# A change to a kernel

A Trainium2 kernel in raw Bass. Each change is traced through the code before it is run; then its result is given, and at the end why.

## The inputs

From the reference program:

~~~python
D_MODEL = 1024
BATCH = 1
SEQ = 512
DEPTH = 1
GRID_W = 64
CTX_LEN = 256
N_BRANCH = 4
MIX_WIDTH = D_MODEL // N_BRANCH
POOL_WINDOWS = (2, 4, 8, 16)
POOL_GROUPS = len(POOL_WINDOWS)
FNET_GROUPS = 4
HYENA_ORDER = 2
HYENA_BANDS = 16
HYENA_POS_DIM = 1 + 2 * HYENA_BANDS
HYENA_FILTER_HIDDEN = 64
HYENA_DECAY_TARGET = 1e-2
HYENA_FAST_DECAY = 0.3
HYENA_SLOW_DECAY = 1.5
HYENA_DECAY_SHIFT = 0.05
SHORT_CONV = 3
NA_HEAD_DIM = 64
NA_HEADS = MIX_WIDTH // NA_HEAD_DIM
NA_WIN_H = 8
NA_WIN_W = 16
FFN_HIDDEN = 2816
EPS = 1e-6
NEG_INF = -1e30
POOL_OFF = 0
FNET_OFF = POOL_OFF + MIX_WIDTH
HYENA_OFF = FNET_OFF + MIX_WIDTH
NA_OFF = HYENA_OFF + 3 * MIX_WIDTH
GATE_OFF = NA_OFF + 3 * MIX_WIDTH
IN_WIDTH = GATE_OFF + N_BRANCH * D_MODEL
N_MIXERS = 2
N_META = 16
FOX_HEADS = 16
FOX_HEAD_DIM = D_MODEL // FOX_HEADS
FOX_Q_BLOCK = 128
HGRN_EXPAND = 128
HGRN_HEADS = D_MODEL // HGRN_EXPAND
HGRN_DK = HGRN_EXPAND
HGRN_DV = D_MODEL // HGRN_HEADS
HGRN_CHUNK = 64
def setup_inputs(seed=0):
    out = dict(first_inputs(seed))
    for name, value in second_inputs(seed + 1).items():
        if name != "x":
            out[name + "_2"] = value
    return out
def setup_inputs(seed=0):
    import zlib
    import numpy as np
    out = dict(_drawn_inputs(seed))
    spreads = {}
    factors = {'ctx': 3.453,
     'b_mod': 4.329,
     'norm1_g': 8.0,
     'norm2_g': 7.646,
     'pool_scale': 8.0,
     'hyena_conv_b': 8.0,
     'hyena_filt_w1': 5.405,
     'hyena_filt_b1': 8.0,
     'hyena_filt_w2': 5.805,
     'hyena_filt_b2': 8.0,
     'hyena_filt_w3': 5.415,
     'hyena_filt_b3': 8.0,
     'hyena_freq': 8.0,
     'na_rpb': 8.0,
     'ffn_conv_b': 8.0,
     'attn_norm_2': 8.0,
     'ffn_norm_2': 3.906,
     'final_norm_2': 2.888,
     'fox_q_norm_2': 8.0,
     'fox_k_norm_2': 8.0}
    for name, (base, spread) in spreads.items():
        noise = np.random.default_rng([zlib.crc32(name.encode()), seed]).standard_normal(out[name].shape)
        drawn = base * np.exp(spread * noise) if base else spread * noise
        out[name] = jnp.asarray(drawn.astype(out[name].dtype))
    for name, factor in factors.items():
        out[name] = (out[name] * factor).astype(out[name].dtype)
    return out
~~~

## The kernel

This version passes the check below. Parts that the changes do not touch are left out, as marked.

~~~python
import math
import numpy as np
import concourse.bass as bass
from concourse import mybir
from concourse.alu_op_type import AluOpType as ALU
F32 = mybir.dt.float32
F32R = mybir.dt.float32r
ACT = mybir.ActivationFunctionType
AX = mybir.AxisListType
L = 512
NT = 528
D = 1024
# ... lines 13 to 24 left out
VOFF = {}
NV = 0
for _name, _n in VEC:
    VOFF[_name] = NV
# ... lines 29 to 34 left out
class Queue:
    def __init__(self, sem):
        self.sem, self.items, self.last = sem, [], None
    def put(self, fn, after=(), chain=True, sem=None, amount=1):
        waits = [t for t in after if t is not None]
        if chain and self.last is not None:
            waits.append(self.last)
        for t in waits:
            t.used = True
        tok = Tok(fn, waits, sem or self.sem, amount)
# ... lines 45 to 65 left out
def build(nc, A, out):
    U8 = 1024
    base = (nc.sbuf_base + 31) // 32 * 32
    def sbt(name, shape, dt, off):
        return nc.alloc_sbuf_tensor_at(name, shape, dt, offset=base + off)
    PS = nc.alloc_psum_tensor("PS", [128, 4096], F32)
    def bank(b, n=512, p0=0, p1=128, off=0):
        return PS[p0:p1, b * 512 + off:b * 512 + off + n]
    def sem(name):
        return nc.alloc_semaphore(name)
    PE, V, S, G, SP = (Queue(sem(n)) for n in ("s_pe", "s_dve", "s_act", "s_pool", "s_sp"))
    def mm(o, l, r, start, stop, after=()):
        NPE[0] += 2 if l.dtype == F32 else 1
        return PE.put(lambda e: e.matmul(o, l, r, start=start, stop=stop), after, chain=False)
    def tr(o, i, ident, after=()):
        NPE[0] += 1
        return PE.put(lambda e: e.transpose(o, i, ident), after, chain=False)
    def act(o, i, f, after=(), bias=None, scale=1.0, accum=None):
        kw = {} if bias is None else {"bias": bias}
        if accum is not None:
            kw["accum_out"] = accum
        return S.put(lambda e: e.activation(o, i, f, scale=scale, **kw), after)
    def tt(o, a, b, op, after=(), q=None):
        return (q or V).put(lambda e: e.tensor_tensor(o, a, b, op), after)
    def ts(o, a, s1, s2, op0, op1=None, after=(), q=None):
        if op1 is None:
            return (q or V).put(lambda e: e.tensor_scalar(o, a, s1, None, op0), after)
        return (q or V).put(lambda e: e.tensor_scalar(o, a, s1, s2, op0, op1), after)
    def stt(o, a, s, b, op0, op1, after=()):
        return V.put(lambda e: e.scalar_tensor_tensor(o, a, s, b, op0, op1), after)
    def cp(o, a, after=(), q=None):
        return (q or V).put(lambda e: e.tensor_copy(o, a), after)
    def rcp(o, a, after=()):
        return V.put(lambda e: e.reciprocal(o, a), after)
    def rmax(o, a, after=(), negate=False):
        return V.put(lambda e: e.tensor_reduce(o, a, AX.X, ALU.max, negate=negate), after)
    def memset(q, o, v, after=()):
        return q.put(lambda e: e.memset(o, v), after)
    nload = [0]
    def load(dst, src, after=(), q=None):
        nload[0] += 1
        s = sem(f"ld{nload[0]}")
        return (q or SP).put(lambda e: e.dma_start(dst, src), after, chain=False, sem=s, amount=16)
    VT = sbt("VT", [128, NV], F32, 0)
    ID = sbt("ID", [128, 128], F32, 1024 + 128)
    ONE = sbt("ONE", [128, 128], F32, 1664)
    MASK = sbt("MASK", [128, 128], F32, 2176)
    MODT = sbt("MODT", [128, 96], F32, 2688)
    SM = sbt("SM", [128, 256], F32, 3072)
    CACT = sbt("CACT", [128, 16], F32, 4096)
    CTMP = sbt("CTMP", [128, 16], F32, 4160)
    RST = sbt("RST", [128, 528], F32, 4224)
    FIX = 6400
    assert NV * 4 <= 1152
    WS = sbt("WS", [128, 3, 2048], F32, FIX)
    WH = sbt("WH", [128, 2, 2048], F32R, FIX + 24 * U8)
    WL = sbt("WL", [128, 2, 2048], F32R, FIX + 40 * U8)
    XO = FIX + 56 * U8
    XH = sbt("XH", [128, 8, NT], F32R, XO)
    XL = sbt("XL", [128, 8, NT], F32R, XO + 16896)
    SQ = sbt("SQ", [128, 8, NT], F32, XO + 16896)
    ZO = XO + 33792
    HH = sbt("HH", [128, 22, L], F32R, ZO)
    HL = sbt("HL", [128, 22, L], F32R, ZO + 45056)
    X = sbt("X", [128, 8, L], F32, ZO + 90112)
    TO = ZO + 90112 + 16384
    T = [sbt(f"T{i}", [128, L], F32, TO + 2048 * i) for i in range(3)]
    assert base + TO + 3 * 2048 <= nc.sbuf_usable_end, (base + TO + 6144, nc.sbuf_usable_end)
    def vec(name, i=0, p0=0, p1=128):
        c = VOFF[name] + i
        return VT[p0:p1, c:c + 1]
    A1, AC, A2, AF, QG, MOD1 = 0, 8, 16, 24, 32, 40
    t_vec = load(VT[:, :], A["vecs"])
    t_id = load(ID[:, :], A["ident"])
    t_mask = load(MASK[:, :], A["causal"])
    t_one = memset(G, ONE[:, :], 1.0)
    w_in = A["w_in"].rearrange("(k p) n -> p k n", p=128)
    w_mod = A["w_mod"].rearrange("(k p) n -> p k n", p=128)
# ... lines 144 to 149 left out
    u_in = A["ffn_w_in"].rearrange("(k p) n -> p k n", p=128)
    u_out = A["ffn_w_out"].rearrange("(k p) n -> p k n", p=128)
    chunks = []
    def cols(w, c, n, raw=False, k0=0, k1=8):
        chunks.append((raw, k1 - k0, n, [(0, w[:, k0:k1, c:c + n])]))
    for i in range(8):
# ... lines 156 to 166 stand in the diff
    for f in range(22):
        chunks.append((False, 8, 256, [(0, w_up[:, :, 128 * f:128 * f + 128]),
                                       (128, w_up[:, :, 2816 + 128 * f:2816 + 128 * f + 128])]))
    for m in range(8):
        for h in range(2):
            cols(w_dn, 128 * m, 128, k0=11 * h, k1=11 * h + 11)
    for i in range(16):
        cols(f_in, 256 * i, 256)
    cols(f_in, 4096, 16)
    for i in range(4):
        cols(f_out, 256 * i, 256)
    for f in range(22):
        chunks.append((False, 8, 256, [(0, u_in[:, :, 128 * f:128 * f + 128]),
                                       (128, u_in[:, :, 2816 + 128 * f:2816 + 128 * f + 128])]))
    for m in range(8):
        for h in range(2):
            cols(u_out, 128 * m, 128, k0=11 * h, k1=11 * h + 11)
    s_ws = [[sem(f"s_ws{i}_{j}") for j in range(2)] for i in range(3)]
    class Stream:
        def __init__(self):
            self.at = -1
# ... lines 188 to 190 left out
            self.left = {}
# ... lines 192 to 195 left out
        def loads(self):
            while self.loaded < len(chunks):
                j = self.loaded
                if j >= 3 and j - 3 not in self.left:
                    return
                raw, nk, n, parts = chunks[j]
                after = self.left[j - 3] if j >= 3 else []
                view = WS[:, j % 3, 0:nk * n].rearrange("p (k n) -> p k n", k=nk)
                toks = []
                for x, (c, src) in enumerate(parts):
                    w = src.shape[2]
                    dst = view[:, :, c:c + w]
                    toks.append(SP.put(lambda e, dst=dst, src=src: e.dma_start(dst, src), after, chain=False,
                                       sem=s_ws[j % 3][x], amount=16))
                self.landed[j] = toks
                self.loaded += 1
        def convert(self, j):
            raw, nk, n, parts = chunks[j]
            if raw or j in self.conv:
# ... lines 215 to 219 left out
            src = WS[:, j % 3, 0:size]
            h = act(WH[:, q % 2, 0:size], src, ACT.Copy, after=[*self.landed[j], old])
            lo = tt(WL[:, q % 2, 0:size], src, WH[:, q % 2, 0:size].bitcast(F32), ALU.subtract, after=[h, old])
            self.conv[j] = (h, lo, q)
            self.left[j] = [h, lo]
            self.nconv += 1
        def next(self):
# ... lines 227 to 233 stand in the diff
            self.loads()
            self.convert(j)
            if j + 1 < len(chunks):
                if j + 1 in self.landed:
                    self.convert(j + 1)
            self.loads()
            raw, nk, n, parts = chunks[j]
            if raw:
                v = WS[:, j % 3, 0:nk * n].rearrange("p (k n) -> p k n", k=nk)
                return v, None, self.landed[j]
            s = self.place[j]
            vh = WH[:, s, 0:nk * n].rearrange("p (k n) -> p k n", k=nk)
            vl = WL[:, s, 0:nk * n].rearrange("p (k n) -> p k n", k=nk)
# ... lines 247 to 252 stand in the diff
        free[b] = []
        return r
    def nextbank(banks=(0, 1, 2)):
        ring[0] += 1
        return banks[ring[0] % len(banks)]
    def prod(o, terms, after=(), first=True, last=True):
        n = len(terms)
        for i, (lh, ll, rh, rl) in enumerate(terms):
            t = mm(o, lh, rh, first and i == 0, False, after if i == 0 else ())
            t = mm(o, lh, rl, False, False)
            t = mm(o, ll, rh, False, last and i == n - 1)
        return t
    def prod32(o, terms, after=()):
        n = len(terms)
        for i, (l, r) in enumerate(terms):
            t = mm(o, l, r, i == 0, i == n - 1, after if i == 0 else ())
        return t
    def split(hi, lo, full, after=()):
# ... lines 271 to 301 stand in the diff
    cc0 = VOFF["cc"]
    s = act(CACT[:, :], VT[:, cc0:cc0 + 16], ACT.Silu, after=[t_vec])
    t_cact = s
    CA = CACT[:, :].rearrange("p (j k) -> p j k", j=2)
    MT = MODT[:, :].rearrange("p (m j) -> p m j", j=2)
    MODB = 7
    t_mod = {}
    def modchunk(i):
        w, _, ready = W.next()
        fr = take(MODB)
        for m in range(2):
            for k in range(8):
                t = mm(bank(MODB, 2, off=2 * (2 * i + m)), w[:, k, 128 * m:128 * m + 128], CA[:, :, k],
                       k == 0, k == 7, [*ready, t_cact, *fr] if k == 0 else ())
        for m in range(2):
            mb = 2 * i + m
            v = ts(MODT[:, 2 * mb:2 * mb + 2], bank(MODB, 2, off=2 * mb), vec("b_mod", mb), None, ALU.add,
# ... lines 319 to 324 stand in the diff
    KR = zone("KR", [128, 4, L], F32, 0)
    KI = zone("KI", [128, 4, L], F32, 8)
    FC = zone("FC", [128, 4, 1024], F32, 16)
    FH = zone("FH", [128, 4, 2, L], F32, 32)
    FP = zone("FP", [128, 4, L], F32, 48)
    FM = zone("FM", [128, 4, L], F32, 56)
# ... lines 331 to 336 left out
    FK = zone("FK", [64, L], F32, 77)
    FS1 = zone("FS1", [65, L], F32, 79)
    FAB = zone("FAB", [128, 2, L], F32, 81)
    FN = zone("FN", [128, 2, 256], F32, 85)
    l_ft = load(FT[:, :], A["feats"])
    l_w1 = load(FW1[:, :], A["filt_w1"])
# ... lines 343 to 350 stand in the diff
        ts(FK[:, :], FA[:, :], 1.0 / TWO_PI, MAGIC, ALU.mult, ALU.add)
        ts(FK[:, :], FK[:, :], -MAGIC, None, ALU.add)
        for c in (C1, C2, C3):
            stt(FA[:, :], FK[:, :], -c, FA[:, :], ALU.mult, ALU.add)
        c = ts(FA[:, :], FA[:, :], 3.1415925, -3.1415925, ALU.min, ALU.max)
# ... lines 356 to 366 stand in the diff
    for p in range(4):
        for o in range(2):
            b = nextbank()
            t = mm(bank(b), FS1[:, 128 * p:128 * p + 128], FW3[:, 512 * o:512 * o + 512], True, True,
                   [s2, one_row, l_w3, *take(b)])
            hv = FH[:, p, o, :]
            v = tt(hv.rearrange("p (d c) -> p d c", d=2), bank(b).rearrange("p (d c) -> p d c", d=2),
                   FD[:, p, :].unsqueeze(1).broadcast_to([128, 2, 256]), ALU.mult, after=[t, l_fd])
# ... lines 375 to 382 stand in the diff
        c = stt(FN[:, o, :], FN[:, o, :], EPS, bank(absb[o], 256, off=256), ALU.add, ALU.add)
        c = rcp(FN[:, o, :], FN[:, o, :])
        free[absb[o]] = [c]
    hm = {}
    for p in range(4):
        for o in range(2):
# ... lines 389 to 411 stand in the diff
        v = tt(SM[:, col:col + 8], SM[:, col:col + 8], VT[:, g1:g1 + 8], ALU.mult)
    t_a1 = v
    def scal(col):
        return lambda k: SM[:, col + k:col + k + 1]
    def vecs(name):
        return lambda k: vec(name, k)
    def modcol(part, j=0):
# ... lines 419 to 430 stand in the diff
    def terms_t(w, wl, tok, XX=(XH, XL)):
        return [(XX[0][:, k, tok[0]:tok[1]], XX[1][:, k, tok[0]:tok[1]], w[:, k, :], wl[:, k, :])
                for k in range(8)]
    def flat(x):
        return [t for y in x for t in y]
# ... lines 436 to 438 left out
    PU = zone("PU", [128, 2, NT], F32, 47.75)
    FU = zone("FU", [128, 2, L], F32, 43.75)
    HV = zone("HV", [128, 6, L], F32, 52)
    Q1 = zone("Q1", [128, 2, L], F32, 64)
    K1 = zone("K1", [128, 2, L], F32, 68)
# ... lines 444 to 451 stand in the diff
        stt(dst[:, 1:L], src[:, 0:L - 1], w[0], dst[:, 1:L], ALU.mult, ALU.add, [a])
        return stt(dst[:, 0:L - 1], src[:, 1:L], w[2], dst[:, 0:L - 1], ALU.mult, ALU.add)
    pj = {}
# ... lines 455 to 463 stand in the diff
                    pj["fnet", m] = v = act(FU[:, m, :], bank(b), ACT.Copy, [t, t_z])
                elif i < 5:
                    c = 2 * (i - 2) + m
                    pj["hy", c] = v = conv3(HV[:, c, :], bank(b), [vec("conv_w", 6 * x + c) for x in range(3)],
                                            vec("conv_b", c), [t, t_fpe])
                elif i == 5:
                    pj["q", m] = v = act(Q1[:, m, :], bank(b), ACT.Copy, [t], scale=0.125)
                else:
                    pj["k", m] = v = act(K1[:, m, :], bank(b), ACT.Copy, [t])
                free[b] = [v]
            if i == 6:
                for m in range(2):
                    b = nextbank()
                    t = prod(bank(b, 256), terms(w, wl, 128 * m, tok=(0, 256), XX=(HCH, HCL)),
                             [*ready, *flat(cn), *take(b)])
                    pj["kc", m] = v = act(KC[:, m, :], bank(b, 256), ACT.Copy, [t])
                    free[b] = [v]
        else:
            for c in range(4):
                b = nextbank()
                t = prod(bank(b, 256), terms_t(w, wl, (128 * c, 128 * c + 128)), [*ready, *take(b)])
                pj["v", c] = v = act(V1[:, c, :], bank(b, 256), ACT.Copy, [t])
                free[b] = [v]
            for c in range(2):
                b = nextbank()
# ... lines 489 to 500 stand in the diff
    CLS = zone("CLS", [128, 4, 1024], F32, 24)
    CC = zone("CC", [128, 256], F32, 110.25)
    AB = zone("AB", [128, 4, 2, 256], F32, 88)
    l_cls = load(CLS[:, :, :], A["four_l"].rearrange("(k p) n -> p k n", p=128), [t_pe_proj], G)
    l_cc = load(CC[:, :], A["four_c"], [t_pe_proj], G)
    ab = {}
    for tb in range(4):
        b = nextbank()
        fr = take(b)
        for fb in range(2):
            t = mm(bank(b, 256, off=256 * fb), FU[:, fb, 128 * tb:128 * tb + 128], CC[:, :], True, True,
                   [l_cc, pj["fnet", 0], pj["fnet", 1], *fr])
        ab[tb] = v = cp(AB[:, tb, :, :].rearrange("p f n -> p (f n)"), bank(b), [t, pj["fnet", 1]])
        free[b] = [v]
    ysplit = {}
    for fb in range(2):
        b = nextbank()
        t = prod32(bank(b), [(AB[:, tb, fb, 128 * x:128 * x + 128], CLS[:, tb, 512 * x:512 * x + 512])
                             for tb in range(4) for x in range(2)], [l_cls, ab[3], *take(b)])
        v = cp(T[0][:, :], bank(b), [t])
        free[b] = [v]
# ... lines 522 to 530 left out
    P2 = zone("P2", [128, 2, NT], F32, 24)
    P4 = zone("P4", [128, 2, NT], F32, 28.5)
    P8 = zone("P8", [128, NT], F32, 33)
# ... lines 534 to 536 left out
    l_cnt = load(CNT[:, :, :], A["inv_cnt"], [t_pe_proj], G)
    l_pw = load(PW[:, :, :], A["pool_wd"], [t_pe_proj], G)
    for m in range(2):
        v = tt(P2[:, m, 1:528], PU[:, m, 0:527], PU[:, m, 1:528], ALU.add, [pj["pool", 0], pj["pool", 1], t_fn, m2])
    for m in range(2):
        tt(P4[:, m, 2:527], P2[:, m, 1:526], P2[:, m, 3:528], ALU.add)
    tt(P8[:, 4:525], P4[:, 1, 2:523], P4[:, 1, 6:527], ALU.add)
    tt(PR[64:128, 1, :], P8[64:128, 4:516], P8[64:128, 12:524], ALU.add)
# ... lines 545 to 553 left out
        free[b] = [c]
# ... lines 555 to 658 left out
    def na_scores(n):
# ... lines 660 to 663 left out
        fr = [*take(b), *take(b + 1), pj["q", h // 2], pj["k", h // 2], pj["kc", h // 2]]
        mm(bank(b), q, K1[a0:a1, h // 2, :], True, True, fr)
        return mm(bank(b + 1, 256), q, KC[a0:a1, h // 2, :], True, True)
    def na_soften(n, t):
# ... lines 668 to 672 left out
        v = tt(tile[:, 0:512], bank(b), BM[:, h, s0:s0 + 512], ALU.add, [t, t_bm, old, t_hs[0]])
        c = cp(tile[:, 512:768], bank(b + 1, 256))
        free[b] = [c]
        free[b + 1] = [c]
        return softmax(tile, 768, AT[:, n % 4, :], None, [])
    def na_pt(n, p):
        fr = [*take(2), *take(3), p]
        for c in range(6):
            t = tr(PS[:, 1024 + 128 * c:1152 + 128 * c], NTP[n % 3][:, 128 * c:128 * c + 128], ID[:, :], fr)
        pe_tr[n] = t
        s = act(NPT[n % 2][:, :, :].rearrange("p c q -> p (c q)"), PS[:, 1024:1792], ACT.Copy,
                [t, pv_last.get(n - 2)])
        free[2] = free[3] = [s]
        return s
    def na_values(n, ready):
# ... lines 688 to 690 left out
        fr = [ready, *take(b), *[pj["v", c] for c in range(4)], pj["vc", 1]]
        for c in range(6):
            v = V1[:, c, 64 * h:64 * h + 64] if c < 4 else VC[:, c - 4, 64 * h:64 * h + 64]
            t = mm(PS[a0:a1, 512 * b + 128 * i:512 * b + 128 * i + 128], v, NPT[n % 2][:, c, :], c == 0, c == 5,
                   fr if c == 0 else ())
        pv_last[n] = t
    def na_finish(n):
# ... lines 698 to 700 left out
        c = act(T[m][:, :], bank(6 + m), ACT.Copy, [pv_last[n], *t_hs])
        free[6 + m] = [c]
        split(YH[:, 6 + m, :], YL[:, 6 + m, :], T[m][:, :], [c])
    attention(16, na_scores, na_soften, None, na_pt, na_values, na_finish)
    t_y = [S.last, V.last]
    t_na_pe = PE.last
    mark("gates and branches")
    GT = [zone("GT0", [128, 8, L], F32, 0), zone("GT1", [128, 8, L], F32, 48)]
    MGH = zone("MGH", [128, 8, L], F32R, 16)
# ... lines 710 to 716 stand in the diff
        for b4 in range(4):
            w, wl, ready = W.next()
            for m in range(2):
                b = nextbank(allb)
# ... lines 721 to 726 stand in the diff
                b = nextbank(allb)
                t = prod(bank(b), [(w[:, 2 * b4 + x, 128 * m:128 * m + 128], wl[:, 2 * b4 + x, 128 * m:128 * m + 128],
                                    YH[:, 2 * b4 + x, :], YL[:, 2 * b4 + x, :]) for x in range(2)],
                         [*ready, *t_y, *take(b)])
                gg = g[:, 2 * b4 + m, :]
                v = tt(gg if b4 else T[m][:, :], gg, bank(b), ALU.mult, [t, tg[b4, m], *mg[-2:]])
                free[b] = [v]
                if b4:
# ... lines 735 to 740 stand in the diff
    x1 = []
    for i in range(4):
        w, wl, ready = W.next()
        for m in range(2):
            b = nextbank(allb)
            k = 2 * i + m
            t = prod(bank(b), terms(w, wl, 128 * m, XX=(MGH, MGL)), [*ready, *mg, *take(b)])
            v = stt(X[:, k, :], bank(b), modcol(2)(k), X[:, k, :], ALU.mult, ALU.add, [t, l_x2])
            free[b] = [v]
# ... lines 750 to 766 stand in the diff
                          vec("fconv_b", f), [ts_[1], *out[-4:]])
                s = act(f1, T[0][:, :], ACT.Silu, [c, *out[-4:]])
                v = tt(f1, f1, bank(bs[0]), ALU.mult, [s, ts_[0]])
                free[bs[1]] = [c]
                free[bs[0]] = [v]
            else:
                s = act(f1, bank(bs[0]), ACT.Silu, [ts_[0], *out[-4:]])
                v = tt(f1, f1, bank(bs[1]), ALU.mult, [s, ts_[1]])
                free[bs[0]] = [s]
                free[bs[1]] = [v]
            out += split(HH[:, f, :], HL[:, f, :], f1, [v])
        return out
    def ffn_down(hid, gate, after):
        res = []
        for k in range(8):
            b = nextbank(allb)
            fr = take(b)
            for h in range(2):
                w, wl, ready = W.next()
                t = prod(bank(b), terms(w, wl, 0, XX=(HH, HL), nk=11, k0=11 * h), [*ready, *hid, *fr],
                         first=h == 0, last=h == 1)
            if gate is None:
                v = tt(X[:, k, :], X[:, k, :], bank(b), ALU.add, [t])
            else:
                v = stt(X[:, k, :], bank(b), gate(k), X[:, k, :], ALU.mult, ALU.add, [t])
            free[b] = [v]
            res.append([v])
        return res
    META = sbt("META", [128, 8, 16], F32, ZO + 110 * U8 + 256)
    l_meta = load(META[:, :, :], A["metaT"].rearrange("(k p) n -> p k n", p=128), [t_bm], G)
    mark("up1")
# ... lines 798 to 808 stand in the diff
    VF = zone("VF", [128, 5, 1024], F32, 32.5)
    FG = zone("FG", [128, 8, L], F32, 52.5)
    NCK = [zone(f"NCK{i}", [128, NT], F32, 68.5 + 2.125 * i) for i in range(2)]
    FTP = [zone(f"FTP{i}", [128, NT], F32, 72.75 + 2.125 * i) for i in range(3)]
    FPT = [zone(f"FPT{i}", [128, 5, 128], F32, 79.25 + 2.5 * i) for i in range(2)]
    CT = zone("CT", [16, NT], F32, 84.25)
# ... lines 815 to 817 left out
    FB = zone("FB", [16, NT], F32, 79.25)
    FE = zone("FE", [16, NT], F32, 81.5)
    FO = zone("FO", [16, NT], F32, 72.75)
    KQ = zone("KQ", [16, NT], F32, 74.875)
    BT = sbt("BT", [128, 4, 4], F32, ZO + 110 * U8 + 768)
    t_dn = PE.last
    l_e16 = load(E16[:, :, :], A["e16"], [t_dn], G)
    l_e2 = load(E2[:, :, :], A["e2"], [t_dn], G)
    qg = ts(SM[:, QG:QG + 1], vec("q_g"), 0.125, None, ALU.mult)
    fox_k = {}
    SQQ = [FTP[2], zone("SQQ1", [128, NT], F32, 81.75)]
    def headnorm(dst, w0, n, sums, gain, last, ncol):
        s = act(KQ[:, 0:ncol], sums, ACT.Sqrt, [last, t_eps], bias=SM[0:16, 255:256], scale=1.0 / 64)
        r = rcp(KQ[:, 0:ncol], KQ[:, 0:ncol], [s])
        for m in range(8):
            if ncol == L:
                b = nextbank((0, 1, 2))
                o = bank(b)
                fr = take(b)
                t = mm(o, E2[:, m, :], KQ[:, 0:L], True, True, [r, l_e2, *fr])
            else:
                b = 3 if m % 2 else 1
                fr = [*take(b), *take(b + 1)]
                o = PS[:, 512 * b + 496:512 * b + 1024]
                mm(PS[:, 512 * b + 496:512 * b + 512], E2[:, m, :], KQ[:, 0:16], True, True, [r, l_e2, *fr])
                t = mm(bank(b + 1), E2[:, m, :], KQ[:, 16:NT], True, True)
            v = stt(dst[:, m, :], dst[:, m, :], gain, o, ALU.mult, ALU.mult, [t])
            if ncol == L:
                free[b] = [v]
            else:
                free[b] = free[b + 1] = [v]
        return v
    sq_free = [None, None]
    for i in range(4):
# ... lines 852 to 859 stand in the diff
            tq = sq_free[m] = mm(bank(7, p1=16), E16[:, mb, :], SQQ[m][:, 0:L], mb == 0, mb == 7,
                                 [s, l_e16, *take(7)])
    tqn = headnorm(QT, 0, L, bank(7, p1=16), SM[:, QG:QG + 1], tq, L)
    free[7] = [tqn]
    for i in range(4):
        w, wl, ready = W.next()
        for m in range(2):
            mb = 2 * i + m
            b = 3 if m % 2 else 1
            fr = [*take(b), *take(b + 1)]
            t = prod(PS[:, 512 * b + 496:512 * b + 512], terms(w, wl, 128 * m, tok=(0, 16)), [*ready, *flat(meta), *fr])
            t = prod(bank(b + 1), terms(w, wl, 128 * m, tok=(16, NT)))
            full = PS[:, 512 * b + 496:512 * b + 1024]
            c = act(KT[:, mb, :], full, ACT.Copy, [t, t_dn])
            s = act(SQQ[m][:, :], full, ACT.Square, [t, sq_free[m]])
            free[b] = free[b + 1] = [s]
            fr = [*take(6), *take(7)] if mb == 0 else []
            mm(PS[0:16, 512 * 6 + 496:512 * 7], E16[:, mb, :], SQQ[m][:, 0:16], mb == 0, mb == 7, [s, *fr])
            tk = sq_free[m] = mm(bank(7, p1=16), E16[:, mb, :], SQQ[m][:, 16:NT], mb == 0, mb == 7)
    tkn = headnorm(KT, 0, NT, PS[0:16, 512 * 6 + 496:512 * 8], vec("k_g"), tk, NT)
    free[6] = free[7] = [tkn]
    mark("fox v,g,f")
    tv = []
    for i in range(4):
        w, wl, ready = W.next()
        for c in range(5):
            n = 128 if c < 4 else 16
            b = nextbank((0, 1, 2, 3))
            t = prod(bank(b, 256, p1=n), terms_t(w, wl, (128 * c, 128 * c + n)), [*ready, *take(b)])
            tv.append(act(VF[0:n, c, 256 * i:256 * i + 256], bank(b, 256, p1=n), ACT.Copy, [t]))
            free[b] = [tv[-1]]
    tgt = []
    for i in range(4):
        w, wl, ready = W.next()
        for m in range(2):
            b = nextbank((0, 1, 2, 3))
            t = prod(bank(b), terms(w, wl, 128 * m, tok=(16, NT)), [*ready, *take(b)])
            s = act(FG[:, 2 * i + m, :], bank(b), ACT.Sigmoid, [t])
            free[b] = [s]
            tgt.append(s)
    w, wl, ready = W.next()
    fr = [*take(4), *take(5)]
    t = prod(PS[0:16, 512 * 4 + 496:512 * 5], terms(w, wl, 0, n=16, tok=(0, 16)), [*ready, *fr])
    t = prod(bank(5, p1=16), terms(w, wl, 0, n=16, tok=(16, NT)))
    ffull = PS[0:16, 512 * 4 + 496:512 * 6]
    v = ts(FB[:, :], ffull, vec("fox_b", 0, 0, 16), None, ALU.add, after=[t])
    free[4] = free[5] = [v]
# ... lines 907 to 912 left out
    fr = take(0)
# ... lines 914 to 916 left out
    free[0] = [t_cq]
# ... lines 918 to 927 left out
        fr = [*take(0), *take(1)]
# ... lines 929 to 931 left out
        free[0] = free[1] = [s]
# ... lines 933 to 941 left out
        fr = [*take(b), *take(b + 1), tqn, tkn]
        mm(PS[:, 512 * b + 496:512 * b + 512], q, KT[a0:a1, h // 2, 0:16], True, True, fr)
        return mm(bank(b + 1, w), q, KT[a0:a1, h // 2, 16:16 + w], True, True)
    def fx_soften(n, t):
# ... lines 946 to 950 left out
        free[2] = free[3] = [v]
        if i == 3:
            prev_h[h] = v
        v = tt(tile[:, w - 128:w], tile[:, w - 128:w], MASK[:, :], ALU.add, [t_mask])
        return softmax(tile, w, BT[:, n % 4, :], None, [])
    def fx_pt(n, p):
        h, i = units[n]
        fr = [*take(4), *take(5), p]
        for c in range(i + 1):
            t = tr(bank(4, 128, off=128 * c), FTP[n % 3][:, 128 * c:128 * c + 128], ID[:, :], fr)
        w = 128 * (i + 1)
        t = tr(bank(5, 128, p1=16), FTP[n % 3][:, w:w + 16], ID[:, :], fr)
        pe_tr[n] = t
        old = pv_last.get(n - 2)
        act(FPT[n % 2][:, 0:i + 1, :].rearrange("p c q -> p (c q)"), bank(4, w), ACT.Copy, [t, old])
        s = act(FPT[n % 2][0:16, 4, :], bank(5, 128, p1=16), ACT.Copy, [t, old])
        free[4] = free[5] = [s]
        return s
    def fx_values(n, ready):
# ... lines 970 to 972 left out
        fr = [ready, *take(b), *tv]
        o = PS[a0:a1, 512 * b + 128 * i:512 * b + 128 * i + 128]
        for c in range(i + 1):
            mm(o, VF[:, c, 64 * h:64 * h + 64], FPT[n % 2][:, c, :], c == 0, False, fr if c == 0 else ())
        pv_last[n] = mm(o, VF[0:16, i + 1, 64 * h:64 * h + 64], FPT[n % 2][0:16, 4, :], False, True)
    t_xo = []
    def fx_finish(n):
# ... lines 980 to 983 left out
        v = tt(T[m % 2][:, :], bank(6 + m % 2), FG[:, m, :], ALU.mult, [pv_last[n], tgt[m], *t_xo[-4:]])
        free[6 + m % 2] = [v]
        t_xo.extend(split(XH[:, m, 16:NT], XL[:, m, 16:NT], T[m % 2][:, :], [v, t_last_proj]))
    attention(64, fx_scores, fx_soften, None, fx_pt, fx_values, fx_finish)
    mark("fox out")
    x3 = []
    for i in range(4):
        w, wl, ready = W.next()
        for m in range(2):
            b = nextbank(allb)
            k = 2 * i + m
            t = prod(bank(b), terms(w, wl, 128 * m, tok=(16, NT)), [*ready, *t_xo, *take(b)])
            v = tt(X[:, k, :], X[:, k, :], bank(b), ALU.add, [t])
            free[b] = [v]
# ... lines 998 to 1011 stand in the diff
    totals = {}
    queues = (PE, V, S, G, SP)
    for t in outs:
        t.used = True
    for q in queues:
        q.count(totals)
    end = [(t.sem, t.value) for t in outs]
    with nc.Block() as block:
        @block.tensor
        def _(e):
            PE.emit(e)
        @block.vector
        def _(e):
            V.emit(e)
        @block.scalar
        def _(e):
            S.emit(e)
        @block.gpsimd
        def _(e):
            G.emit(e)
        @block.sync
        def _(e):
# ... lines 1034 to 1036 left out
def constants():
# ... lines 1038 to 1041 left out
    dft = np.concatenate([np.cos(ang), np.sin(ang)], 1)
# ... lines 1043 to 1058 left out
    tt = np.arange(L)
    inv = np.zeros((128, 2, L))
    for g, win in enumerate((2, 4, 8, 16)):
        lo = np.clip(tt - win // 2, 0, L)
        hi = np.clip(tt - win // 2 + win, 0, L)
        inv[64 * (g % 2):64 * (g % 2) + 64, g // 2, :] = 1.0 / (hi - lo)
    col = np.arange(64)
    c0 = np.clip(col - 8, 0, 48)
# ... lines 1067 to 1083 left out
def pack(x):
    A = {}
    vecs = np.zeros((128, NV), np.float32)
    def put(name, a):
        vecs[:a.shape[0], VOFF[name]:VOFF[name] + a.shape[1]] = a
    def cols(a):
        return a.reshape(-1, 128).T
# ... lines 1091 to 1152 left out
~~~

## The check

Each version is built for the chip and then run in the instruction-level simulator with its race detector on. The run must end, and the outputs must be finite and agree with the reference within bounds. A version can fail by a data race, a semaphore race, a deadlock, NaN or inf, wrong values, a read of memory that it has not written, or a refusal by the build. The simulator fills memory that was never written with NaN and refuses most reads of bytes that still belong to an earlier tile. The race detector takes semaphore waits and drains, with what follows from them, as order. Queue order serves between TensorE's matmuls and transposes, except in the row-tile case below; on another engine it does not order a compute instruction's write after an earlier compute instruction's read, whatever the distance. It also counts as data races, when nothing orders them, two engines on one PSUM bank and 32-partition quadrant, reads included; two matmuls from different row tiles of one tiling mode into one bank and quadrant; and two Pool instructions in which different Q7 cores both read or both write the same 16 partitions, the cores being counted from each operand's start partition. A wait on an engine's compute instruction covers its earlier compute instructions. Most reads of SBUF or PSUM bytes last written under another tensor's name are refused, padding included.

## Change 1, to the kernel above

~~~diff
--- before.py
+++ after.py
@@ -156,11 +156,10 @@
         cols(w_mod, 256 * i, 256, raw=True)
     for i in range(8):
         cols(w_in, 256 * i, 256)
-        cols(w_mod, 256 * (8 + 2 * i), 256, raw=True)
-        cols(w_mod, 256 * (9 + 2 * i), 256, raw=True)
     for dd in range(4):
         for b in range(4):
             cols(w_in, 2048 + b * 1024 + dd * 256, 256)
+            cols(w_mod, 256 * (8 + 4 * dd + b), 256, raw=True)
         cols(w_br, dd * 256, 256)
     for i in range(4):
         cols(w_out, 256 * i, 256)
@@ -227,7 +226,7 @@
             if self.at >= 0:
                 if self.at in self.conv:
                     self.done[self.conv[self.at][2]] = PE.last
-                else:
+                elif self.at not in self.left:
                     self.left[self.at] = [PE.last]
             self.at += 1
             j = self.at
@@ -247,6 +246,7 @@
             return vh, vl, [self.conv[j][0], self.conv[j][1]]
     W = Stream()
     free = {b: [] for b in range(8)}
+    t_rst = [None]
     ring = [0]
     def take(b):
         r = free[b]
@@ -271,31 +271,62 @@
         h = act(hi, full, ACT.Copy, after=after)
         l = tt(lo, full, hi.bitcast(F32), ALU.subtract, after=[h, *after])
         return [h, l]
-    def rms(src, n, c0, scales, shifts, dst, sq, after, ready=(), full=False):
-        b = nextbank()
-        fr = take(b)
+    def rms_stats(sq, after, src, n, c0, stat, ready=()):
+        blocks = [(x, min(128, n - x)) for x in range(0, n, 128)]
+        nb, w = len(blocks), blocks[0][1]
+        fr = [t for i in range(nb) for t in take(3 + i)]
         for k in range(8):
             s = act(sq[:, k, c0:c0 + n], src(k), ACT.Square, after=[*after[k], *(ready if k == 0 else ())])
-            t = mm(bank(b, n), ONE[:, :], sq[:, k, c0:c0 + n], k == 0, k == 7, [s, t_one, *fr])
-        s = act(RST[:, 0:n], bank(b, n), ACT.Sqrt, after=[t, t_eps], bias=SM[:, 255:256], scale=1.0 / D)
-        free[b] = [s]
-        r = rcp(RST[:, 0:n], RST[:, 0:n], after=[s])
+            for i, (x, w) in enumerate(blocks):
+                t = mm(bank(3 + i, 1, p1=w), sq[:, k, c0 + x:c0 + x + w], ONE[:, 0:1], k == 0, k == 7,
+                       [s, t_one, *fr] if i == 0 else ())
+        sums = PS[0:w, 1536:1536 + 512 * nb].rearrange("p (i c) -> p i c", c=512)[:, :, 0]
+        s = act(stat[0:w, 0:nb], sums, ACT.Sqrt, after=[t, t_eps], bias=SM[0:w, 255:256], scale=1.0 / D)
+        for i in range(nb):
+            free[3 + i] = [s]
+        r = rcp(stat[0:w, 0:nb], stat[0:w, 0:nb], after=[s])
+        b = 3
+        fr = take(b)
+        for i, (x, w) in enumerate(blocks):
+            v = ts(RST[0:w, x:x + w], ID[0:w, 0:w], stat[0:w, i:i + 1], None, ALU.mult, after=[t_id, t_rst[0]])
+            t = mm(bank(b, w, off=x), ONE[0:w, :], RST[0:w, x:x + w], True, True, [v, *fr])
+        t_rst[0] = t
+        return b, t
+    def rms_apply(st, src, n, c0, scales, shifts, dst, sq, ready=(), full=False):
+        b, t = st
         toks = []
+        late = None
         for k in range(8):
-            cell = sq[:, k, c0:c0 + n]
-            x = tt(cell, src(k), RST[:, 0:n], ALU.mult, after=[r, t])
+            cell = dst(k) if full else sq[:, k, c0:c0 + n]
+            v = stt(cell, src(k), scales(k), bank(b, n), ALU.mult, ALU.mult, after=[t, *ready])
             if full:
-                toks.append([act(dst(k), cell, ACT.Copy, after=[x, *ready], scale=scales(k))])
+                toks.append([v])
                 continue
-            if shifts is not None:
-                f = act(cell, cell, ACT.Identity, after=[x, *ready], bias=shifts(k), scale=scales(k))
+            hi, lo = dst(k)
+            if shifts is None:
+                h = act(hi, cell, ACT.Copy, after=[v, *ready])
+                now = lambda hi=hi, lo=lo, h=h, cell=cell: toks.append(
+                    [h, tt(lo, cell, hi.bitcast(F32), ALU.subtract, after=[h])])
             else:
-                f = act(cell, cell, ACT.Copy, after=[x, *ready], scale=scales(k))
-            hi, lo = dst(k)
-            h = act(hi, cell, ACT.Copy, after=[f])
-            l = tt(lo, cell, hi.bitcast(F32), ALU.subtract, after=[h])
-            toks.append([h, l])
+                h = act(hi, cell, ACT.Identity, after=[v, *ready], bias=shifts(k))
+                now = lambda hi=hi, lo=lo, h=h, cell=cell, k=k: toks.append(
+                    [h, stt(lo, cell, shifts(k), hi.bitcast(F32), ALU.add, ALU.subtract, after=[h])])
+            if late:
+                late()
+            late = now
+        free[b] = [v]
+        if late:
+            late()
         return toks
+    def prodk(outs, terms_of, after, ready_k):
+        for k in range(8):
+            for x, o in enumerate(outs):
+                lh, ll, rh, rl = terms_of[x][k]
+                w = [*after, *ready_k[k]] if x == 0 else ()
+                mm(o, lh, rh, k == 0, False, w)
+                mm(o, lh, rl, False, False)
+                t = mm(o, ll, rh, False, k == 7)
+        return t
     t_eps = memset(G, SM[:, 255:256], EPS)
     def mark(name):
         PHASES.append((name, NPE[0]))
@@ -319,6 +350,26 @@
                    after=[t, t_vec])
             t_mod[mb] = v
         free[MODB] = [v]
+    MACC = sbt("MACC", [128, 256], F32, ZO + 111 * U8)
+    def modchunk_v(i):
+        w, _, ready = W.next()
+        for k in range(8):
+            if k == 0:
+                v = ts(MACC[:, :], w[:, k, :], CACT[:, k:k + 1], None, ALU.mult, after=[*ready, t_cact, *t_macc])
+            else:
+                v = stt(MACC[:, :], w[:, k, :], CACT[:, k:k + 1], MACC[:, :], ALU.mult, ALU.add)
+        W.left[W.at] = [v]
+        def rest():
+            fr = take(MODB)
+            for m in range(2):
+                t = mm(bank(MODB, 1, off=m), MACC[:, 128 * m:128 * m + 128], ONE[:, 0:1], True, True, [v, *fr])
+            t_macc[:] = [t]
+            o = MODT[:, 4 * i:4 * i + 4].rearrange("p (m j) -> p m j", j=2)[:, :, 0]
+            u = tt(o, bank(MODB, 2), VT[:, 2 * i:2 * i + 2], ALU.add, after=[t])
+            free[MODB] = [u]
+            t_mod[2 * i] = t_mod[2 * i + 1] = u
+        return rest
+    t_macc = []
     mark("hyena filters")
     def zone(name, shape, dt, k):
         return sbt(name, shape, dt, ZO + int(k * U8))
@@ -343,8 +394,10 @@
     l_w2 = load(FW2[:, :], A["filt_w2"])
     l_w3 = load(FW3[:, :], A["filt_w3"])
     l_fd = load(FD[:, :, :], A["decay"].rearrange("(k p) n -> p k n", p=128))
-    l_fc = load(FC[:, :, :], A["dft"].rearrange("(k p) n -> p k n", p=128))
     W.loads()
+    xsrc = A["xT"].rearrange("(k p) n -> p k n", p=128)
+    l_x = load(X[:, :, :], xsrc, q=S)
+    l_fc = load(FC[:, :, :], A["dft"].rearrange("(k p) n -> p k n", p=128), q=S)
     def sine(o, pre, bname, after, busy=()):
         a = ts(FA[:, :], pre, vec(bname, 0, 0, 64), vec("f_freq", 0, 0, 64), ALU.add, ALU.mult,
                after=[*after, *busy, t_vec])
@@ -356,11 +409,18 @@
         s = act(o, FA[:, :], ACT.Sin, after=[c])
         return a, s
     one_row = memset(G, FS1[64:65, :], 1.0)
+    modchunk(0)
     t = mm(bank(3, p1=64), FW1[:, :], FT[:, :], True, True, [l_ft, l_w1])
     _, s1 = sine(FS1[0:64, :], bank(3, p1=64), "f_b1", [t])
+    modchunk(1)
+    modchunk(2)
+    xk = lambda k: X[:, k, :]
     t = mm(bank(4, p1=64), FW2[:, :], FS1[0:64, :], True, True, [s1, l_w2])
     _, s2 = sine(FS1[0:64, :], bank(4, p1=64), "f_b2", [t], [s1])
     free[3] = free[4] = [s2]
+    modchunk(3)
+    ST = SM[:, 240:252]
+    xst = rms_stats(SQ, [[l_x]] * 8, xk, L, 0, ST)
     absb = [5, 6]
     tabs = [None, None]
     hs = {}
@@ -375,8 +435,9 @@
             free[b] = [v]
             i = (2 * p + o) % 2
             s = act(FAB[:, i, :], hv, ACT.Abs, after=[v, tabs[i]])
-            tabs[i] = mm(bank(absb[o]), ONE[:, :], FAB[:, i, :], p == 0, p == 3, [s, t_one])
+            tabs[i] = mm(bank(absb[o]), ONE[:, :], FAB[:, i, :], p == 0, p == 3, [s, t_one, *take(absb[o])])
             hs[p, o] = v
+        modchunk(4 + p)
     z0 = memset(V, FH[0:1, 0, :, 256:512], 0.0, after=[s])
     for o in range(2):
         c = cp(FN[:, o, :], bank(absb[o], 256), after=tabs)
@@ -389,23 +450,8 @@
             hf, hb = FH[:, p, o, 0:256], FH[:, p, o, 256:512]
             tt(FP[:, p, 256 * o:256 * o + 256], hf, hb, ALU.add)
             hm[p] = tt(FM[:, p, 256 * o:256 * o + 256], hf, hb, ALU.subtract)
-    FNF = FN[:, :, :].rearrange("p o c -> p (o c)")
-    for j in range(4):
-        for kind, (src, dst) in enumerate(((FP, KR), (FM, KI))):
-            b = nextbank()
-            t = prod32(bank(b), [(FC[:, s_, 512 * kind + 128 * j:512 * kind + 128 * j + 128], src[:, s_, :])
-                                 for s_ in range(4)], [l_fc, hm[3], *take(b)])
-            v = stt(dst[:, j, :], bank(b), 1.0 / 512.0, FNF, ALU.mult, ALU.mult, after=[t])
-            free[b] = [v]
-    t_filter = v
-    t_fpe = t
     mark("modulation of the first norm")
     CTX = zone("CTX", [128, 8, 256], F32, 16)
-    l_ctx = load(CTX[:, :, :], A["ctxT"].rearrange("(k p) n -> p k n", p=128), after=[t_fpe], q=G)
-    xsrc = A["xT"].rearrange("(k p) n -> p k n", p=128)
-    l_x = load(X[:, :, :], xsrc)
-    for i in range(8):
-        modchunk(i)
     g1 = VOFF["norm1_g"]
     for j, col in ((0, A1), (1, AC)):
         v = ts(SM[:, col:col + 8], MT[:, 8:16, j], 1.0, None, ALU.add)
@@ -419,12 +465,25 @@
         return lambda k: MT[:, 8 * part + k, j:j + 1]
     def xdst(c0, n):
         return lambda k: (XH[:, k, c0:c0 + n], XL[:, k, c0:c0 + n])
-    xn = rms(lambda k: X[:, k, :], L, 0, scal(A1), modcol(0), xdst(0, L), SQ, [[l_x]] * 8, [t_a1])
+    xn = rms_apply(xst, xk, L, 0, scal(A1), modcol(0), xdst(0, L), SQ, [t_a1])
+    FNF = FN[:, :, :].rearrange("p o c -> p (o c)")
+    for j in range(4):
+        for kind, (src, dst) in enumerate(((FP, KR), (FM, KI))):
+            b = nextbank((0, 1, 2))
+            t = prod32(bank(b), [(FC[:, s_, 512 * kind + 128 * j:512 * kind + 128 * j + 128], src[:, s_, :])
+                                 for s_ in range(4)], [l_fc, hm[3], *take(b)])
+            v = stt(dst[:, j, :], bank(b), 1.0 / 512.0, FNF, ALU.mult, ALU.mult, after=[t])
+            free[b] = [v]
+    t_filter = v
+    t_fpe = t
+    l_ctx = load(CTX[:, :, :], A["ctxT"].rearrange("(k p) n -> p k n", p=128), after=[t_fpe], q=G)
     HCH = zone("HCH", [128, 8, 256], F32R, 24)
     HCL = zone("HCL", [128, 8, 256], F32R, 32)
-    SQC = zone("SQC", [128, 8, 256], F32, 40)
-    cn = rms(lambda k: CTX[:, k, :], 256, 0, scal(AC), modcol(0, 1), lambda k: (HCH[:, k, :], HCL[:, k, :]),
-             SQC, [[l_ctx]] * 8, [t_a1, t_fpe])
+    SQC = zone("SQC", [128, 8, 256], F32, 72)
+    def ctxnorm():
+        st = rms_stats(SQC, [[l_ctx]] * 8, lambda k: CTX[:, k, :], 256, 0, ST, [t_fpe])
+        return rms_apply(st, lambda k: CTX[:, k, :], 256, 0, scal(AC), modcol(0, 1),
+                         lambda k: (HCH[:, k, :], HCL[:, k, :]), SQC, [t_a1, t_fpe])
     def terms(w, wl, c, n=128, tok=(0, L), XX=(XH, XL), nk=8, k0=0):
         return [(w[:, k, c:c + n], wl[:, k, c:c + n], XX[0][:, k0 + k, tok[0]:tok[1]],
                  XX[1][:, k0 + k, tok[0]:tok[1]]) for k in range(nk)]
@@ -444,8 +503,7 @@
     V1 = zone("V1", [128, 4, 256], F32, 20)
     KC = zone("KC", [128, 2, 256], F32, 16)
     VC = zone("VC", [128, 2, 256], F32, 18)
-    t_z = cn[-1][-1]
-    m1 = memset(G, PU[:, :, 0:8], 0.0, [t_filter, t_fpe, t_z])
+    m1 = memset(G, PU[:, :, 0:8], 0.0, [t_filter, t_fpe])
     m2 = memset(G, PU[:, :, 520:528], 0.0)
     def conv3(dst, src, w, bias, after):
         a = act(dst, src, ACT.Identity, after=after, bias=bias, scale=w[1])
@@ -455,9 +513,16 @@
     for i in range(8):
         w, wl, ready = W.next()
         if i < 7:
+            if i == 0:
+                bb = [nextbank(), nextbank()]
+                tf = prodk([bank(b) for b in bb], [terms(w, wl, 128 * m) for m in range(2)],
+                           [*ready, *take(bb[0]), *take(bb[1])], xn)
             for m in range(2):
-                b = nextbank()
-                t = prod(bank(b), terms(w, wl, 128 * m), [*ready, *flat(xn), *take(b)])
+                if i == 0:
+                    b, t = bb[m], tf
+                else:
+                    b = nextbank()
+                    t = prod(bank(b), terms(w, wl, 128 * m), [*ready, *flat(xn), *take(b)])
                 if i == 0:
                     pj["pool", m] = v = cp(PU[:, m, 8:520], bank(b), [t, m2])
                 elif i == 1:
@@ -489,12 +554,10 @@
                 t = prod(bank(b, 256), terms_t(w, wl, (128 * c, 128 * c + 128), XX=(HCH, HCL)), [*take(b)])
                 pj["vc", c] = v = act(VC[:, c, :], bank(b, 256), ACT.Copy, [t])
                 free[b] = [v]
-        modchunk(8 + 2 * i)
-        modchunk(9 + 2 * i)
+        if i == 0:
+            cn = ctxnorm()
+            t_z = cn[-1][-1]
     t_pe_proj = PE.last
-    g2 = VOFF["norm2_g"]
-    v = ts(SM[:, A2:A2 + 8], MT[:, 32:40, 0], 1.0, None, ALU.add)
-    t_a2 = tt(SM[:, A2:A2 + 8], SM[:, A2:A2 + 8], VT[:, g2:g2 + 8], ALU.mult)
     def half(m):
         return 64 * (m % 2), 64 * (m % 2) + 64
     mark("fourier mixer")
@@ -710,7 +773,8 @@
     MGL = zone("MGL", [128, 8, L], F32R, 32)
     gt_free = [[t_na_pe, *t_y], [t_na_pe, *t_y]]
     mg = []
-    allb = (0, 1, 2, 3, 4, 5, 6)
+    later = []
+    allb = (0, 1, 2)
     for dd in range(4):
         g = GT[dd % 2]
         tg = {}
@@ -721,6 +785,9 @@
                 t = prod(bank(b), terms(w, wl, 128 * m), [*ready, *take(b)])
                 tg[b4, m] = s = act(g[:, 2 * b4 + m, :], bank(b), ACT.Sigmoid, [t, *gt_free[dd % 2]])
                 free[b] = [s]
+                if later:
+                    later.pop()()
+            later.append(modchunk_v(8 + 4 * dd + b4))
         w, wl, ready = W.next()
         for m in range(2):
             for b4 in range(4):
@@ -735,6 +802,10 @@
                     v = tt(T[m][:, :], T[m][:, :], gg, ALU.add)
             mg += split(MGH[:, 2 * dd + m, :], MGL[:, 2 * dd + m, :], T[m][:, :], [v, t_na_pe])
         gt_free[dd % 2] = [v]
+    later.pop()()
+    g2 = VOFF["norm2_g"]
+    v = ts(SM[:, A2:A2 + 8], MT[:, 32:40, 0], 1.0, None, ALU.add)
+    t_a2 = tt(SM[:, A2:A2 + 8], SM[:, A2:A2 + 8], VT[:, g2:g2 + 8], ALU.mult)
     t_br = PE.last
     l_x2 = load(X[:, :, :], xsrc, [t_br], G)
     mark("output projection, residual")
@@ -750,17 +821,18 @@
             x1.append([v])
     t_xfree = PE.last
     mark("norm2")
-    xk = lambda k: X[:, k, :]
-    xn = rms(xk, L, 0, scal(A2), modcol(3), xdst(0, L), SQ, x1, [t_xfree, t_a2])
+    xn = rms_apply(rms_stats(SQ, x1, xk, L, 0, ST, [t_xfree]), xk, L, 0, scal(A2), modcol(3), xdst(0, L), SQ, [t_a2])
     def ffn_up(xn, c0, conv):
         out = []
         for f in range(22):
             w, wl, ready = W.next()
             bs = [nextbank(allb), nextbank(allb)]
             ts_ = []
-            for m in range(2):
-                ts_.append(prod(bank(bs[m]), terms(w, wl, 128 * m, tok=(c0, c0 + L)),
-                                [*ready, *flat(xn), *take(bs[m])]))
+            tm = [terms(w, wl, 128 * m, tok=(c0, c0 + L)) for m in range(2)]
+            if f == 0:
+                ts_ = [prodk([bank(b) for b in bs], tm, [*ready, *take(bs[0]), *take(bs[1])], xn)] * 2
+            for m in range(2 if f else 0):
+                ts_.append(prod(bank(bs[m]), tm[m], [*ready, *flat(xn), *take(bs[m])]))
             f1 = T[1 + f % 2][:, :]
             if conv:
                 c = conv3(T[0][:, :], bank(bs[1]), [vec("fconv_w", 22 * x + f) for x in range(3)],
@@ -798,11 +870,13 @@
     hid = ffn_up(xn, 0, True)
     t_upe = PE.last
     mark("down1")
+    mk = lambda k: META[:, k, :]
+    meta = rms_apply(rms_stats(SQ, [[l_meta]] * 8, mk, 16, 0, ST, [t_upe]), mk, 16, 0, vecs("attn_g"), None,
+                     xdst(0, 16), SQ)
     x2 = ffn_down(hid, modcol(5), [])
     mark("norms3")
-    meta = rms(lambda k: META[:, k, :], 16, 0, vecs("attn_g"), None, xdst(0, 16), SQ, [[l_meta]] * 8, [t_upe])
-    h1 = rms(xk, L, 16, vecs("final_g"), None, lambda k: X[:, k, :], SQ, x2, [t_upe], full=True)
-    xn = rms(xk, L, 16, vecs("attn_g"), None, xdst(16, L), SQ, h1)
+    h1 = rms_apply(rms_stats(SQ, x2, xk, L, 16, ST, [t_upe]), xk, L, 16, vecs("final_g"), None, xk, SQ, full=True)
+    xn = rms_apply(rms_stats(SQ, h1, xk, L, 16, ST), xk, L, 16, vecs("attn_g"), None, xdst(16, L), SQ)
     mark("forgetting attention")
     QT = zone("QT", [128, 8, L], F32, 0)
     KT = zone("KT", [128, 8, NT], F32, 16)
@@ -852,8 +926,15 @@
         w, wl, ready = W.next()
         for m in range(2):
             mb = 2 * i + m
-            b = nextbank((0, 1, 2))
-            t = prod(bank(b), terms(w, wl, 128 * m, tok=(16, NT)), [*ready, *flat(xn), *take(b)])
+            if mb == 0:
+                bb = [nextbank((0, 1, 2)), nextbank((0, 1, 2))]
+                tf = prodk([bank(b) for b in bb], [terms(w, wl, 128 * x, tok=(16, NT)) for x in range(2)],
+                           [*ready, *take(bb[0]), *take(bb[1])], xn)
+            if i == 0:
+                b, t = bb[m], tf
+            else:
+                b = nextbank((0, 1, 2))
+                t = prod(bank(b), terms(w, wl, 128 * m, tok=(16, NT)), [*ready, *flat(xn), *take(b)])
             c = act(QT[:, mb, :], bank(b), ACT.Copy, [t, t_dn])
             s = act(SQQ[m][:, 0:L], bank(b), ACT.Square, [t, sq_free[m]])
             free[b] = [s]
@@ -998,14 +1079,14 @@
             x3.append([v])
     t_fo = PE.last
     mark("norm4")
-    xn = rms(xk, L, 16, vecs("ffn_g"), None, xdst(16, L), SQ, x3, [t_fo])
+    xn = rms_apply(rms_stats(SQ, x3, xk, L, 16, ST, [t_fo]), xk, L, 16, vecs("ffn_g"), None, xdst(16, L), SQ)
     mark("up2")
     hid = ffn_up(xn, 16, False)
     t_up2 = PE.last
     mark("down2")
     x4 = ffn_down(hid, None, [])
     mark("norm5")
-    y = rms(xk, L, 16, vecs("final2_g"), None, lambda k: X[:, k, :], SQ, x4, [t_up2], full=True)
+    y = rms_apply(rms_stats(SQ, x4, xk, L, 16, ST, [t_up2]), xk, L, 16, vecs("final2_g"), None, xk, SQ, full=True)
     outs = []
     for k in range(8):
         outs.append(load(out[128 * k:128 * k + 128, :], X[:, k, :], y[k]))
~~~

### Trace

1. Inventory, in diff order.
   - Chunk list: the sixteen late `w_mod` chunks move behind the gate chunks, indices `8 + 4 * dd + b`.
   - `Stream.next`: `left` is kept if already set. New `t_rst`.
   - `rms` becomes `rms_stats` (banks 3..6, `SM` 240:252, `RST` diagonal, bank 3 broadcast) and `rms_apply`. New `prodk`.
   - `modchunk_v`: `MACC`, bank 7, `MODT` j=0 columns.
   - Filters: `l_x`, `l_fc` on the S queue; modchunks 0..7 and the x statistics are interleaved; `take(absb[o])` is added.
   - KR/KI products follow the x norm. `SQC` moves from zone 40 to 72; `ctxnorm` runs after i == 0; `m1` drops `t_z`.
   - Gates: `later`, `allb` cut to 0..2; A2 moves. Norm2, meta, norms3, norm4 and norm5 use the new pair; `prodk` is called at three places, for first products.

2. Stream order. Chunks 0..7 are raw, consumed by `modchunk(0)`, then 1, 2, 3, then `4 + p`. Eight `w_in` chunks follow with no modchunk between, as the loop now has. In gates the list is gate, mod ×4, branch; the code calls `W.next()`, then `modchunk_v(8 + 4 * dd + b4)`, then the branch `W.next()`. Indices run 8..11, a middle 16..19, last 20..23, all of 24 chunks.

3. Can slot `j % 3` be reloaded while VectorE reads it? `W.left[W.at] = [v]` names the last `stt`, and `elif self.at not in self.left` preserves it. The load of j+3 waits on it, and the first `ts` waited on `*ready`, so the slot's DMA semaphore has no overlapping increments. Raw chunks take no conversion slot; the conversion slot two back is released with `PE.last` on leaving it. Closed.

4. `modchunk_v` values. `CACT[:, k:k+1]` for k=0..7 is the j=0 half of `(j k)`. `MACC` [128,256] is reduced over partitions by `ONE[:, 0:1]`, giving bank 7 columns 0 and 1; each is a single start matmul, so the second clearing bits loses no sum. The next chunk's first write of `MACC` waits `*t_macc`: `later.pop()()` runs before the next `modchunk_v`, so that token exists. The last one runs after the dd loop, before A2. Only j=0 is written; A2, `modcol(2)`, `modcol(3)`, `modcol(5)` read j=0, and the j=1 readers use blocks 0..15 from the old `modchunk`.

5. The bias reads `VT[:, 2 * i:2 * i + 2]`, whereas the old helper reads `vec("b_mod", mb)`, column `VOFF["b_mod"] + mb`. These agree only if `b_mod` is first in `VEC`. The table's lines are left out, so this stays undecided and supports no failure.

6. `MACC` space. ZO = 6400 + 57344 + 33792 = 97536; `MACC` ends at 97536 + 114688 = 212224 plus `base`. The Trainium skill gives about 208 KiB usable, 212992, leaving 768 bytes less the base, which is not printed. `CC` at 110.25 already ends at 211456. `META` ends at 110.75 and `BT` at 110.8125, below 111. `CC` overlaps `MACC` in 111..111.25: `CC` is read by TensorE in the Fourier part, and VectorE reaches `MACC` only after NA results that waited on later PE work. Ordered.

7. `rms_stats`, n=512: four blocks, banks 3, 4, 5, 6, each with its own group over k. `w` ends at 128. For n=16 one block, w=16. All `take` tokens sit on block 0's matmul; TensorE order covers the others. `sums` is [w, nb] with step 512, partition from dim 0. The Sqrt waits the last matmul; bank 3 is then rewritten after that Sqrt through `take(3)`. The diagonal times `ONE[0:w, :]` yields the reciprocal root by token on all 128 partitions. Each 128-column piece is one start matmul in disjoint columns, so nothing accumulates across them.

8. Could `RST` or `ST` be overwritten early? `RST` writes wait `t_rst[0]`. The new Sqrt on `ST` waits a matmul queued after the broadcast that waited on the old reader `v`. Closed.

9. Who touches bank 3 between `xst` and its apply? The filters use 0..2, 5, 6 and 7; the sines that used 3 and 4 end before, and `free[3] = free[4] = [s2]` is taken. Banks 5 and 6 were last read by the Sqrt; the new `*take(absb[o])` carries that wait at p=0 and is empty afterwards.

10. `rms_apply`. The `stt` has one PSUM input and one SBUF input, legal. With a shift, hi = round(cell + shift) and lo = cell + shift − hi, the same value as before. `late` defers each lo by one k, with defaults binding its own names; eight tokens come out in order for `prodk`. `XL` shares bytes with `SQ`: lo reads cell k and writes the same k, after `h` has read it. In the full form `X` is overwritten after t, which follows every Square. The second norms3 statistics wait `h1[k]`, itself after the first sums, so PE has finished with `SQ`.

11. Early `l_x`: the old load had no wait either, and visible filter zones stop at 87 while `X` starts at 88. `l_fc` writes 16..32 before any other user; `l_ctx` waits `t_fpe`. The Queue's treatment of a DMA as last is left out; the adjacent S instructions, Silu and Sin, share no bytes.

12. `SQC` at 72..80 lies over `FK` and `FS1`. The Squares wait `t_fpe`, whose matmuls waited `hm[3]`, after all sine and filter work. `PU` and `FU` no longer overlap `SQC`, so removing `t_z` from `m1` is covered: the FH and FP readers end by `t_filter`, `t_fpe`. Filter weights possibly at 72..77 were read by PE before `t_fpe`. `t_z` is set at i == 0 and first read at i == 1. `KC`, `V1` over `CTX` are written after products that waited `cn`.

13. `prodk`: two banks, waits at x == 0 per k, start at k == 0, stop at k == 7 on both. In `ffn_up` both entries of `ts_` are the final token. In fox, `bb` and `tf` exist before m == 1. Three banks in `allb` merely recycle sooner, through `take`. Gate `rest` uses bank 7, freed by `na_finish`.

14. Meta before down1: squares wait `t_upe`, columns 0:16 of XH/XL; later norms write 16:528 only, so meta's halves survive. Down1 reads HH/HL and banks 0..2.

15. Deadlock: every added wait names a token already created in trace order, so no cycle forms.

16. Weighing. No printed line breaks order, names or values. The riskiest new access is VectorE reading a streamed slot, closed by `W.left[W.at] = [v]`. The unresolved points are the raw `VT` column, which would yield wrong values if `b_mod` is not first, and the narrow space sum. The forecast is a pass.

Verdict before the run: it passes the check (chance of passing: 82 in 100).

### Result

The version passed the check.

## Why change 1 passed

A near version failed with a data race:

~~~text
RaceCondition: Single-core race (core 0)
WRITE(SQC_90) without proper synchronization with prior op WRITE(PU_93) which is Pool instruction #9, but this WRITE is only synchronized with Pool instructions through #7.
Prior Instruction I-14521 :  PL Memset wait:S[ld11]>=16 out=[dt.float32@PU_93_set:[[1056, 128], [528, 2], [1, 8]]] mode=Const constant=0  update:S[s_pool]++1
Current Instruction I-12264 : ACT Activation wait:S[s_act]>=37 out=[dt.float32@SQC_90_set+1792:[[2048, 128], [1, 256]]] in=[dt.float32@CTX_87_set+1792:[[2048, 128], [1, 256]], 0, 1, 0] func=ActivationFunctionType.Square  update:S[s_act]++1
~~~

From that version to this one:

~~~diff
--- before.py
+++ after.py
@@ -480,5 +480,5 @@
     HCH = zone("HCH", [128, 8, 256], F32R, 24)
     HCL = zone("HCL", [128, 8, 256], F32R, 32)
-    SQC = zone("SQC", [128, 8, 256], F32, 40)
+    SQC = zone("SQC", [128, 8, 256], F32, 72)
     def ctxnorm():
         st = rms_stats(SQC, [[l_ctx]] * 8, lambda k: CTX[:, k, :], 256, 0, ST, [t_fpe])
~~~

The easiest place to break was the context norm's scratch. `ctxnorm()` now runs after the first projection, while `m1` loses its `t_z` wait and is issued before it. `SQC = zone("SQC", [128, 8, 256], F32, 72)` keeps this right. It spans 72 to 80 KiB, past `K1`, which ends at 72. By code order its older filter bytes are finished with at `t_fpe`, on which the Squares wait.

In the near version `SQC` spans 40 to 48 KiB, while `PU` starts at 47.75 and ends at 51.875. They share 256 bytes, the last 64 columns of cell k = 7. The message names exactly this pair: the Square at `SQC_90_set+1792`, where 1792 = 7 * 256, and the Pool memset of `PU` columns 0:8. The Square is synchronized with Pool only through #7, and the memset is #9.

Formerly `t_z` placed `m1` after the whole context norm, so the overlap was harmless. A wait alone from the Square to `m1` would still have let the Square overwrite the zeros and the pool projection's columns 8 to 63 (not run). The deciding rule comes from the message and the stated check: writes by two engines to shared bytes need a semaphore order. The addresses come from the code.

On a chip. No chip run of this version is shown, and a pass in the simulator leaves that open.

The trace in hindsight. The forecast was right. Step 12 decided it: it placed `SQC` at 72..80, noted that `PU` and `FU` no longer overlap it, and tied the dropped `t_z` to that. Recounted: `MACC` ends at 212224 and `CC` at 211456, both plus `base`; `FN` ends at 87 KiB; dd = 2 gives indices 16..19. Step 5 rested on the left-out `VEC` table; the pass settles that `VT[:, 2 * i:2 * i + 2]` gives values within bounds. The space doubt in step 6 is settled for the build, while its order argument leans on partly unprinted attention code. Step 11 left the queue's treatment of a DMA open, and step 12 only guessed at filter weights in 72..77; the simulator pass reports no race there.

To carry over. When a norm is moved later and a wait on its result is dropped, compute the byte ranges of its scratch against every buffer now written before it, since the dropped wait may have been what kept an overlap harmless.
